# A change to a kernel

A Trainium2 kernel in raw Bass. Each change is traced through the code before it is run; then its result is given, and at the end why.

## The inputs

From the reference program:

~~~python
D_MODEL = 1024
BATCH = 1
SEQ = 1024
DEPTH = 1
DEC_BATCH = 8
DEC_SEQ = 8
PAST_LEN = 8192
PAGE_SIZE = 128
HEAD_DIM = 64
N_HEADS_A = D_MODEL // 128
WIDTH_A = N_HEADS_A * HEAD_DIM
WIDTH_B = D_MODEL - WIDTH_A
MIX_WIDTH = WIDTH_A + WIDTH_B
DILATED_BRANCHES = ((128, 1), (512, 4), (2048, 16))
WIN_MAX = 2048
CONV_WIDTH = 31
D_FF = 2816
N_MEM = 256
N_HEADS_X = 4
HEAD_DIM_X = D_MODEL // N_HEADS_X
EPS = 1e-6
kernel_name = 'hybrid_dilated_conformer_decoder_step'
_drawn_inputs = setup_inputs
def setup_inputs(seed: int = 0) -> dict:
    key = jax.random.key(seed)
    ks = iter(jax.random.split(key, 48))
    nrm = lambda shape, scale: jax.random.normal(next(ks), shape, jnp.float32) * scale
    gain = lambda shape: 1.0 + nrm(shape, 0.02)
    w_buf = min(WIN_MAX, PAST_LEN)
    L = DEPTH
    return {
        'x_prompt': nrm((BATCH, SEQ, D_MODEL), 1.0),
        'x_sample': nrm((DEC_BATCH, DEC_SEQ, D_MODEL), 1.0),
        'mem_prompt': nrm((BATCH, N_MEM, D_MODEL), 1.0),
        'cache_win_k': nrm((L, DEC_BATCH, w_buf, N_HEADS_A, HEAD_DIM), 1.0),
        'cache_win_v': nrm((L, DEC_BATCH, w_buf, N_HEADS_A, HEAD_DIM), 1.0),
        'cache_conv': nrm((L, DEC_BATCH, CONV_WIDTH - 1, WIDTH_B), 0.5),
        'cache_mem_k': nrm((L, DEC_BATCH, N_MEM, N_HEADS_X, HEAD_DIM_X), 1.0),
        'cache_mem_v': nrm((L, DEC_BATCH, N_MEM, N_HEADS_X, HEAD_DIM_X), 1.0),
        'ffn1_norm': gain((L, D_MODEL)),
        'ffn1_gate': nrm((L, D_MODEL, D_FF), D_MODEL ** -0.5),
        'ffn1_up': nrm((L, D_MODEL, D_FF), D_MODEL ** -0.5),
        'ffn1_down': nrm((L, D_FF, D_MODEL), D_FF ** -0.5),
        'mix_norm': gain((L, D_MODEL)),
        'w_in': nrm((L, D_MODEL, 3 * WIDTH_A + 2 * WIDTH_B), D_MODEL ** -0.5),
        'conv_w': nrm((L, CONV_WIDTH, WIDTH_B), CONV_WIDTH ** -0.5),
        'conv_b': nrm((L, WIDTH_B), 0.02),
        'conv_ln_g': gain((L, WIDTH_B)),
        'conv_ln_b': nrm((L, WIDTH_B), 0.02),
        'w_out': nrm((L, MIX_WIDTH, D_MODEL), MIX_WIDTH ** -0.5),
        'xattn_norm': gain((L, D_MODEL)),
        'mem_norm': gain((L, D_MODEL)),
        'w_cq': nrm((L, D_MODEL, N_HEADS_X * HEAD_DIM_X), D_MODEL ** -0.5),
        'w_ck': nrm((L, D_MODEL, N_HEADS_X * HEAD_DIM_X), D_MODEL ** -0.5),
        'w_cv': nrm((L, D_MODEL, N_HEADS_X * HEAD_DIM_X), D_MODEL ** -0.5),
        'w_co': nrm((L, N_HEADS_X * HEAD_DIM_X, D_MODEL), (N_HEADS_X * HEAD_DIM_X) ** -0.5),
        'ffn2_norm': gain((L, D_MODEL)),
        'ffn2_gate': nrm((L, D_MODEL, D_FF), D_MODEL ** -0.5),
        'ffn2_up': nrm((L, D_MODEL, D_FF), D_MODEL ** -0.5),
        'ffn2_down': nrm((L, D_FF, D_MODEL), D_FF ** -0.5),
        'final_norm': gain((D_MODEL,)),
    }
def setup_inputs(seed=0):
    import zlib
    import numpy as np
    out = dict(_drawn_inputs(seed))
    spreads = {}
    factors = {'ffn1_norm': 6.81,
     'mix_norm': 2.694,
     'conv_b': 3.682,
     'conv_ln_g': 50.52,
     'conv_ln_b': 59.304,
     'xattn_norm': 23.089,
     'mem_norm': 8.644,
     'ffn2_norm': 26.368,
     'final_norm': 25.104,
     'cache_win_k': 2.756,
     'cache_win_v': 3.339}
    for name, (base, spread) in spreads.items():
        noise = np.random.default_rng([zlib.crc32(name.encode()), seed]).standard_normal(out[name].shape)
        drawn = base * np.exp(spread * noise) if base else spread * noise
        out[name] = __import__('jax').numpy.asarray(drawn.astype(out[name].dtype))
    for name, factor in factors.items():
        out[name] = (out[name] * factor).astype(out[name].dtype)
    return out
~~~

## The kernel

This version passes the check below. Parts that the changes do not touch are left out, as marked.

~~~python
from collections import defaultdict
from contextlib import ExitStack
import concourse.bass as bass
import numpy as np
from concourse import mybir
F32 = mybir.dt.float32
F32R = mybir.dt.float32r
ALU = mybir.AluOpType
ACT = mybir.ActivationFunctionType
AX = mybir.AxisListType
P = 128
D = 1024
KT = D // P
SEQ, NB, TS = 1024, 8, 8
TSAMP = NB * TS
T = SEQ + TSAMP
CHUNKS = [(0, 384), (384, 384), (768, T - 768)]
NC = len(CHUNKS)
DFF = 2816
FG = DFF // (2 * P)
H, HD = 8, 64
WA = H * HD
CT = WA // P
CONVW = 31
# ... lines 25 to 33 left out
QT = SEQ // P
MT = NMEM // P
SLOTS = 4
# ... lines 37 to 42 left out
DIL = 4
# ... lines 44 to 46 left out
FAR = P // DIL
BW = FAR * (QT - 2) + 2 * P
# ... lines 49 to 77 left out
def decoder_layer(nc, I, O):
    ctx = ExitStack()
    def sem(name):
        return ctx.enter_context(nc.semaphore(name))
    def alloc(stack, name, shape, dt=F32):
        return stack.enter_context(nc.sbuf_tensor(name, shape, dt))
    z = nc.dram_tensor("z_scratch", (20 * P, T), F32).ap()
    zx = nc.dram_tensor("zx_scratch", (KT * P, T), F32).ap()
    mix = nc.dram_tensor("mix_scratch", (KT * P, T), F32).ap()
# ... lines 87 to 92 left out
    ident = alloc(ctx, "ident", [P, P])
    ones = alloc(ctx, "ones", [P, P])
    vecs = alloc(ctx, "vecs", [P, 61])
# ... lines 96 to 98 left out
    V_CB, V_LG, V_LB = 48, 52, 56
# ... lines 100 to 105 left out
    with ExitStack() as g:
# ... lines 107 to 149 left out
        with ExitStack() as f:
            Us = alloc(f, "Us", [P, CT, NB, PAD + TS])
            U = alloc(f, "U", [P, CT, T])
            ya = alloc(f, "ya", [P, CT, T])
            with ExitStack() as q:
                cc_in = alloc(q, "cc_in", [4 * PAD, 2, WA])
            stage3 = alloc(f, "stage3", [P, 2, T])
            with ExitStack() as q:
# ... lines 158 to 160 left out
            with ExitStack() as q:
                tapped = alloc(q, "tapped", [P, 2, CONVW, TSAMP])
            sq_ln = alloc(f, "sq_ln", [P, CT, T - 768])
# ... lines 164 to 166 left out
    with ExitStack() as g:
        ucs = alloc(g, "ucs", [4 * PAD, 3, WA])
    ahead = ExitStack()
    sbias = alloc(ahead, "sbias", [P, NKEY])
    Qall = alloc(ahead, "Qall", [P, CT, TSAMP])
    Kall = alloc(ahead, "Kall", [P, CT, TSAMP])
# ... lines 173 to 195 stand in the diff
        Kc = alloc(g, "Kc", [P, 6, 512])
        Kt = alloc(g, "Kt", [P, CT, SQ * TS])
        Ss = alloc(g, "Ss", [P, NKEY])
        halves = alloc(g, "halves", [P, H * TS])
        sstat = alloc(g, "sstat", [P, 8])
        mix0 = alloc(g, "mix0", [P, MIX0])
        Vw = alloc(g, "Vw", [P, 2, OB + RB, WA])
        oS = alloc(g, "oS", [P, CT, NB, TS])
        PTs = alloc(g, "PTs", [P, HB + 1, P])
        OV = alloc(g, "OV", [P, WA])
    ahead.close()
    with ExitStack() as g:
        xq.append(alloc(g, "xq1", [P, 2, SEQ]))
        xo = alloc(g, "xo", [P, 2, 2, SEQ])
# ... lines 210 to 215 left out
        cq = alloc(g, "cq", [P, KT, TSAMP])
        below = alloc(g, "below", [P, GAP + 2 * KT * T - 6 * SEQ - 4 * KT * NMEM - 6 * NMEM - 20 - KT * (4 * HX * TS + TSAMP)])
# ... lines 218 to 230 left out
    ps = ctx.enter_context(nc.psum_tensor("ps", [P, 8, 512], F32))
# ... lines 232 to 235 left out
    unit_done = sem("unit_done")
    met = sem("met")
    phase_end = sem("phase_end")
    OUT = O
# ... lines 240 to 243 left out
    UNIT = {}
# ... lines 245 to 248 left out
    COL = UNIT
# ... lines 250 to 268 left out
    S = {n: Sems(n) for n in ("st", "mk", "conv", "pa", "sa", "xa", "xs")}
# ... lines 270 to 284 left out
    shared, base = {}, defaultdict(int)
# ... lines 286 to 290 left out
        S[n] = Sems("g", shared, base)
# ... lines 292 to 305 left out
    win_s = {n: OUT[f"new_win_{n}_sample"].rearrange("o b t h e -> (o b t) (h e)") for n in "kv"}
# ... lines 307 to 310 left out
    WN, WP = len(wsteps), len(wsteps) // 2
# ... lines 312 to 388 left out
    def arrive(eng):
        eng.drain().then_inc(phase_end, 1)
    def barrier(eng, n):
        eng.drain().then_inc(phase_end, 1)
        eng.wait_ge(phase_end, 3 * n)
    @block.sync
    def _(sp):
        def load_unit(parity, split_needed, src, dst=None):
            sp.wait_ge(w_split, split_needed)
            sp.dma_start(raw[:, parity] if dst is None else dst, src).then_inc(raw_full[parity], 16)
        def ffn_loads(name, s):
# ... lines 400 to 417 left out
            def rest(i):
# ... lines 419 to 422 left out
                for w in range(2):
                    for q, need in ((2, 5), (3, 6), (0, 0), (1, 7)):
                        if need:
                            sp.wait_ge(s["lo"], i * NS + (lo + NP + 7 * w + need))
                        else:
                            sp.wait_ge(s["mix"], i * 8 + (mix_ + 4 * w + 4))
# ... lines 429 to 475 left out
        for name, c0, n in rows:
# ... lines 477 to 485 left out
        sp.dma_start(cc_in[:], cache_conv).then_inc(S["conv"]["cc_in"], 16)
        sp.wait_ge(N1["lo"], N1.base["lo"] + NP + NS * REST)
        in_loads()
        A, NM = S["pa"], S["nm"]
        def load_pair(i, p):
            for dst, r0 in ((qT, 0), (kTp, CT), (vT, 2 * CT)):
                sp.dma_start(dst[:, p], z[(2 * i + r0 + p) * P:(2 * i + r0 + p + 1) * P, 0:SEQ]
                             ).then_inc(A[f"in{p}"], 16)
# ... lines 494 to 508 stand in the diff
            for p in range(2):
                sp.wait_ge(A["s_full"], i * WN + WP * (p + 1))
                load_pair(i, p)
                sp.wait_ge(A["s_free"], i * (2 * WN) + 2 * WP * (p + 1))
                load_bias(i, p)
        first_loads("w_out")
        B = S["sa"]
        sp.wait_ge(S["conv"]["ucst"], 32)
        sp.dma_start(sbias[:], I["sample_bias"]).then_inc(B["bias"], 16)
        for dst, r0 in ((Qall, 0), (Kall, CT)):
            sp.dma_start(dst[:], z[r0 * P:(r0 + CT) * P, SEQ:T].rearrange("(k p) t -> p k t", p=P)
                         ).then_inc(B["qk_in"], 16)
        def load_rows(dst, n, b, done):
            c = win_c[n][bass.ds(b, 1), :, :].rearrange("b w e -> (b w) e")
            old = c[0:OLD, :].rearrange("(n g s r) e -> n g s (r e)", g=32, s=8, r=2)
            for n_ in range(OB // 2):
                sp.dma_start(dst[:, 2 * n_:2 * n_ + 2, :], old[n_, :, 0:4]).then_inc(done, 16)
            sp.dma_start(dst[:, OB:OB + RB, :], c[OLD:WBUF, :].rearrange("(p r) e -> p r e", r=RB)).then_inc(done, 16)
        def load_keys(b, slot):
            load_rows(Kw[slot], "k", b, B[f"k{slot}"])
        def load_values(b, slot, row):
            sp.wait_ge(B["v_used"], b + 1)
            load_rows(Vw[:, slot], "v", b, B[f"v{slot}"])
            sp.dma_start(Vn[:, slot], win_s["v"][bass.ds(row, TS), :]).then_inc(B[f"v{slot}"], 16)
        load_keys(0, 0)
        sp.wait_ge(phase_end, 3 * 5)
        sp.wait_ge(A["kst"], 32 * (H // 2) + 32)
        for p in range(2):
            sp.wait_ge(A[f"ost{p}"], 16 * (H // 4) + 16)
# ... lines 538 to 551 left out
        sp.wait_ge(B["o_free"], 1 + 2 * NB)
# ... lines 553 to 572 left out
        sp.wait_ge(phase_end, 3 * 8)
# ... lines 574 to 586 left out
        sp.dma_start(cq[:], zx[:, SEQ:T].rearrange("(k p) t -> p k t", p=P)).then_inc(Y["q_in"], 16)
# ... lines 588 to 623 left out
        for t in range(QT + 1):
            n = P if t < QT else TSAMP
            sp.wait_ge(F["tok"], F.base["tok"] + 2 * (t + 1))
            dst = yp[t * P:t * P + n, :] if t < QT else OUT["y_sample"].rearrange("b t d -> (b t) d")
            sp.dma_start(dst, ytok[0:n, t, :]).then_inc(F["out0"], 16)
        sp.wait_ge(F["out0"], F.base["out0"] + 16 * (QT + 1))
    @block.gpsimd
    def _(pool):
        pool.memset(ident[:], 0.0).then_inc(setup_done, 1)
# ... lines 633 to 646 left out
        def ffn_split(name, s):
# ... lines 648 to 652 left out
            for n in range(NP):
                q = n % 4 if n < 8 else (0, 2, 1, 3)[n - 8]
                pool.wait_ge(s[f"in{q}"], s.base[f"in{q}"] + 16 * (n // 4 + 1))
                if n < RING:
                    pool.wait_ge(unit_done, UNIT[name] + n // 2 + 1)
# ... lines 658 to 660 left out
            def rest(i):
# ... lines 662 to 675 left out
                def add(w, j, out, a, b, op):
                    pool.tensor_tensor(out, a, b, op).then_inc(s["mix"], 1)
                    pool.wait_ge(s["mix"], i * 8 + (mix_ + 4 * w + j + 1))
# ... lines 679 to 696 left out
                for n, q in enumerate((0, 2, 1, 3)):
# ... lines 698 to 701 left out
        def col_split(name, n, first=0, hi_here=True):
            u0, c0 = UNIT[name] + first, COL[name] + first
            with pool.Fori(0, n // 4) as i:
                for j in range(4):
# ... lines 706 to 711 left out
                    split(j % 2, i * 32 + 16 * ((u0 + j) // 2 + 1), i * 4 + (u0 + j), unit_hi(j), unit_lo(j),
                          unit_done, i * 4 + (c0 + j + 1), hi_here)
        def sort_classes():
            A = S["pa"]
            for i in range(H // 4):
                for p in range(2):
# ... lines 718 to 730 stand in the diff
        for name, n in plan:
            if name == "w_out":
                sort_classes()
# ... lines 734 to 738 left out
    def _(pe):
        pe.sem_inc(unit_done, SLOTS)
# ... lines 741 to 748 left out
        def norm(s, chunks, sqt):
            for c, (c0, n) in enumerate(chunks):
                for k in range(KT):
                    pe.wait_ge(s["sq"], s.base["sq"] + c * KT + k + 1)
                    pe.matmul(ps[:, 5 + c, 0:n], ones[:], sqt[:, k % 4, 0:n], start=(k == 0),
                              stop=(k == KT - 1)).then_inc(s["summed"], 1)
# ... lines 755 to 861 left out
        def proj(name, s, nunits, chunks, ah, al, h_need, beside_last=None):
            u0 = UNIT[name]
            nc_ = len(chunks)
            def four(i, beside=None):
                for w in range(4):
                    pe.wait_ge(w_split, i * 4 + (u0 + w + 3))
                    for c, (c0, n) in enumerate(chunks):
# ... lines 869 to 876 left out
                        mm.then_inc(s["part"] if c < nc_ - 1 else unit_done, 1)
# ... lines 878 to 886 left out
        def out_proj(name, s, sn):
            u0 = UNIT[name]
            def row_sum(c):
# ... lines 890 to 893 left out
                pe.matmul(ps[:, 5 + c, 0:n], ones[:], sq[:, j % 4, 0:n], start=False, stop=True
                          ).then_inc(sn["summed"], 1)
            for w in range(KT):
                pe.wait_ge(w_split, u0 + w + 3)
                for c, (c0, n) in enumerate(CHUNKS):
# ... lines 899 to 908 left out
                    mm.then_inc(s["part"] if c < NC - 1 else unit_done, 1)
            for c in range(1, NC):
                row_sum(c)
        def query_proj(s):
            u0 = UNIT["w_cq"]
            with pe.Fori(0, KT // 4) as i:
                for c, (c0, n) in enumerate(CHUNKS):
                    for w in range(4):
# ... lines 917 to 924 left out
                        mm.then_inc(s["part"] if c < NC - 1 else unit_done, 1)
        L, Z, C, M = S["load"], S["st"], S["conv"], S["mk"]
# ... lines 927 to 944 left out
        def spread(t):
            n, c = tile_rows(MT + t), t // 3
            pe.wait_ge(Z["diag"], t + 1)
            if t == 0:
                pe.wait_ge(L["vecs"], L.base["vecs"] + 2)
# ... lines 950 to 953 left out
        def kv_unit(u):
# ... lines 955 to 962 left out
            mm.then_inc(unit_done, 1)
        def kv_tokens(j):
# ... lines 965 to 967 left out
            for g_ in range(4):
# ... lines 969 to 974 left out
                mm.then_inc(M["tok_t"], 1)
# ... lines 976 to 1026 left out
        def ln_sums():
            N = S["ln"]
            for c, (c0, w) in enumerate(CHUNKS):
# ... lines 1030 to 1032 left out
                mm.then_inc(N["summed"], 1)
# ... lines 1034 to 1038 left out
        proj("w_in", S["nm"], 20, CHUNKS, hh, hl, lambda c, k: KT * c + k + 1, beside_projection)
        arrive(pe)
        pe.wait_ge(S["ln"]["var"], S["ln"].base["var"] + NC)
        for k in range(CT):
            pe.wait_ge(C["ug"], k + 1)
            pe.transpose(ps[0:PAD, 4 + k, 0:P], U[:, k, SEQ:SEQ + PAD], ident[:])
            for a in range(2):
                mm = pe.transpose(ps[0:120, 4 + k, (a + 1) * P:(a + 2) * P], cct[:, k, a, :], ident[:])
            mm.then_inc(C["ut"], 1)
# ... lines 1048 to 1059 stand in the diff
            def tbank():
                b = 4 + tf[0] % 2
                pe.wait_ge(A["t_free"], i * WT + (tf[0] + 1))
                tf[0] += 1
                return b
            def tokens(src, p, half):
                b = tbank()
                for k in range(4):
                    mm = pe.transpose(ps[:, b, k * P:(k + 1) * P], src[:, p, (4 * half + k) * P:(4 * half + k + 1) * P],
                                      ident[:])
                mm.then_inc(A["t_full"], 1)
            def scores(n):
                p, t = wsteps[n]
                if n % WP == 0:
                    pe.wait_ge(A[f"in{p}"], i * 64 + 64)
                    pe.wait_ge(A["sorted"], i * 6 + (3 * p + 1))
                if t == 2:
                    pe.wait_ge(A["sorted"], i * 6 + (3 * p + 2))
# ... lines 1078 to 1090 stand in the diff
            def turn(n, h):
                p, t = wsteps[n]
                pe.wait_ge(A["e"], i * (2 * WN) + (2 * n + h + 1))
                b = tbank()
                for k, (c, w) in reversed(list(enumerate(sum(blocks(t), [])))):
                    mm = pe.transpose(ps[0:w, b, k * P:(k + 1) * P], Sb[:, n % 2, h, c:c + w], ident[:])
                mm.then_inc(A["t_full"], 1)
# ... lines 1098 to 1105 stand in the diff
                for k in range(len(whole)):
                    for h in range(2):
                        mm = pe.matmul(ps[:, 6 + n % 2, 64 * h:64 * h + 64], PT[:, n % 2, h, len(cuts) + k, :],
                                       vtok[:, p, t + 1 - len(whole) + k, 64 * h:64 * h + 64], start=(k == 0 and h == 0),
                                       stop=(k == len(whole) - 1 and not cuts), skip_group_check=True)
                for k, (c, w) in enumerate(cuts):
                    for h in range(2):
                        for r in range(DIL):
                            mm = pe.matmul(ps[FAR * r:FAR * (r + 1), 6 + n % 2, 64 * h:64 * h + 64],
                                           PT[0:w, n % 2, h, k, FAR * r:FAR * (r + 1)],
# ... lines 1116 to 1121 stand in the diff
                pe.transpose(ps[:, 6 + n % 2, P:2 * P], O2[:, n % 2].rearrange("p h e -> p (h e)"), ident[:]
                             ).then_inc(A["o_full"], 1)
            scores(0)
            for half in range(2):
                tokens(vT, 0, half)
# ... lines 1127 to 1132 stand in the diff
                        if kind == "f":
                            pe.wait_ge(A["sorted"], i * 6 + (3 * p_ + 3))
                        tokens({"f": vc, "v": vT, "k": kTp}[kind], p_, half)
# ... lines 1136 to 1148 left out
        for i in range(NB // SQ):
# ... lines 1150 to 1162 left out
            def scores(q, k):
                if q % 2 == 0 and k == 0:
                    pe.wait_ge(B["q"], i * (2 * H + 1) + H * (q // 2 + 1) + 1)
# ... lines 1166 to 1204 left out
            def turn_output(q):
                pe.wait_ge(B["ov"], i * SQ + (q + 1))
                pe.wait_ge(B["o_free"], i * (2 * SQ) + (2 * q + 1))
# ... lines 1208 to 1238 left out
        for i in range(HX // 2):
# ... lines 1240 to 1254 left out
            def xvalues(n):
                p, t = xsteps[n]
                pe.wait_ge(X["t_free"], i * XN + (n + 3))
                pe.wait_ge(X["o_free"], i * XN + (n + 1))
# ... lines 1259 to 1356 left out
    def _(act):
        def norm(s, chunks, src, sqt, rst, tbt, hit, split=True):
            for what, c, m in norm_order(len(chunks)):
                c0, n = chunks[c]
                if what == "sq":
                    j = c * KT + m
                    if j >= 4:
                        act.wait_ge(s["summed"], s.base["summed"] + j - 3)
# ... lines 1365 to 1372 left out
        def ffn(s):
            pg, pp, ad, sg, prod, hhi = (s.base[n] for n in ("gate", "pp", "part", "sg", "prod", "hhi"))
            pp += 28
            def turned(q):
                act.wait_ge(s["summed"], s.base["summed"] + q + 1)
# ... lines 1378 to 1385 left out
            def silu(j):
# ... lines 1387 to 1389 left out
                act.activation(gated[:, f, c0:c0 + n], ps[:, j % 4, 0:n], ACT.Silu).then_inc(s["sg"], 1)
# ... lines 1391 to 1411 left out
            def halved(i):
                def keep(w, m, dst, bank):
                    for c in range(2):
                        act.wait_ge(s["pp"], i * 28 + (pp + 14 * w + 2 * m + c + 1))
                        act.copy(part(dst, *((0, 0), (1, 1), (1, 0))[m], c), ps[:, bank + c, 0:CW]).then_inc(s["up"], 1)
                def silu_sum(n, f, t):
                    for c in range(2):
                        act.wait_ge(s["part"], i * 12 + (ad + 2 * n + c + 1))
                        act.activation(part(gated, f, t, c), part(gated, f, t, c), ACT.Silu).then_inc(s["sg"], 1)
# ... lines 1421 to 1430 left out
                for c in range(2):
                    act.wait_ge(s["pp"], i * 28 + (pp + 12 + c + 1))
                    act.activation(part(gated, 0, 1, c), ps[:, c, 0:CW], ACT.Silu).then_inc(s["sg"], 1)
# ... lines 1434 to 1442 left out
        def store_proj(name, s, stg, nunits, first, dst):
            with act.Fori(0, nunits // 4) as i:
                for w in range(4):
                    act.wait_ge(s[f"st{w % 2}"], s.base[f"st{w % 2}"] + i * 32 + 16 * (w // 2 + 1))
                    for c, (c0, n) in enumerate(CHUNKS):
# ... lines 1448 to 1450 left out
                        else:
                            act.wait_ge(unit_done, i * 4 + (SLOTS + COL[name] + first + w + 1))
                        act.copy(stg[:, w % 2, c0:c0 + n], ps[:, j % 4, 0:n]).then_inc(s["free"], 1)
                    act.wait_ge(s["free"], s.base["free"] + i * 12 + (4 + NC * (first + w + 1)))
                    act.dma_start(dst[bass.ds(i * (4 * P) + w * P, P), :], stg[:, w % 2, :]
                                  ).then_inc(s[f"st{w % 2}"], 16)
            for w in range(2):
                act.wait_ge(s[f"st{w}"], s.base[f"st{w}"] + 8 * nunits + 16)
        def gate_units(s):
            C = S["conv"]
            with act.Fori(0, CT // 2) as i:
                for w in range(4):
                    k = bass.ds(i * 2 + w // 2, 1)
                    for c, (c0, n) in enumerate(CHUNKS):
# ... lines 1465 to 1467 left out
                        else:
                            act.wait_ge(unit_done, i * 4 + (SLOTS + COL["w_in"] + w + 1))
# ... lines 1470 to 1479 left out
        def tap_samples(k):
            C = S["conv"]
# ... lines 1482 to 1484 left out
            for t in range(CONVW):
                out = tapped[:, k % 2, t, :].rearrange("p (b t) -> p b t", t=TS)
                if t == 0:
                    act.activation(out, Us[:, k, :, t:t + TS], ACT.Identity, scale=taps[:, k, t:t + 1],
                                   bias=vecs[:, V_CB + k:V_CB + k + 1]).then_inc(C["tapped"], 1)
# ... lines 1490 to 1492 left out
        def ln_squares():
            C, N = S["conv"], S["ln"]
            for c, (c0, n) in enumerate(CHUNKS):
                for k in range(CT):
                    act.wait_ge(C["xc"], c * CT + k + 1)
                    act.activation(square_home(c)[:, k, 0:n], ya[:, k, c0:c0 + n], ACT.Square).then_inc(N["sq"], 1)
        def ln_roots():
            C, N = S["conv"], S["ln"]
# ... lines 1501 to 1516 stand in the diff
                act.wait_ge(s[f"st{w % 2}"], s.base[f"st{w % 2}"] + 16 * (u // 2 + 1))
                for c, (c0, n) in enumerate(CHUNKS):
                    if c < NC - 1:
                        act.wait_ge(s["part"], s.base["part"] + 2 * (2 * CT + u) + c + 1)
# ... lines 1521 to 1526 stand in the diff
                    tap_samples(k)
                if u == 3 * CT - 3:
                    ln_squares()
                if u == 3 * CT - 2:
                    ln_roots()
        def split_input(s):
            for c, (c0, n) in enumerate(CHUNKS):
                kn = KT // len(MIX[c])
                for k in range(KT):
                    if k % kn == 0:
                        act.wait_ge(s[MIX[c][k // kn]], s.base[MIX[c][k // kn]] + 16)
                    if s is S["sc"] and c == NC - 1 and k == 0:
# ... lines 1539 to 1541 left out
        def out_norm(s, sn, beside_last=None):
            def square(j):
# ... lines 1544 to 1548 left out
                dst = sums[:, c, 0:n] if w == 0 else sq[:, j % 4, 0:n]
                act.activation(dst, x[:, w, c0:c0 + n], ACT.Square).then_inc(sn["sq"], 1)
# ... lines 1551 to 1553 left out
            for what, c, k in tail_order():
# ... lines 1555 to 1557 left out
                elif what == "root":
                    act.wait_ge(sn["summed"], sn.base["summed"] + c + 1)
# ... lines 1560 to 1567 left out
        def copy_queries(i, c):
            s, (c0, n) = S["nx"], CHUNKS[c]
            for w in range(4):
# ... lines 1571 to 1574 left out
                else:
                    act.wait_ge(unit_done, i * 4 + SLOTS + COL["w_cq"] + w + 1)
# ... lines 1577 to 1586 left out
        for w in range(2):
            act.sem_inc(S["nm"][f"st{w}"], 16)
# ... lines 1589 to 1605 left out
        def kv_out(u):
            act.wait_ge(unit_done, SLOTS + u + 1)
# ... lines 1608 to 1611 left out
        def kv_tokens(j):
            if j == 1:
                act.wait_ge(M["kvst"], 16)
            for g_ in range(4):
                t, h = divmod(g_, 2)
                act.wait_ge(M["tok_t"], 4 * j + g_ + 1)
# ... lines 1618 to 1658 left out
        norm(S["nm"], CHUNKS, x, sq3, rs3, tb3, hh)
        gate_units(S["nm"])
        store_units(S["nm"])
        arrive(act)
        C = S["conv"]
# ... lines 1664 to 1667 left out
                     ).then_inc(C["ucs"], 1)
        act.wait_ge(C["ucs"], 2 * CT)
        act.dma_start(new_conv_p, ucs[0:PAD, 0, :]).then_inc(C["ucst"], 16)
# ... lines 1671 to 1682 stand in the diff
            tf = [0]
            def evac(dst):
                act.wait_ge(A["t_full"], i * WT + (tf[0] + 1))
                nb = dst.shape[1]
                act.copy(dst, ps[:, 4 + tf[0] % 2, 0:nb * P].rearrange("p (k c) -> p k c", c=P)
                         ).then_inc(A["t_free"], 1)
                tf[0] += 1
            def tokens(kind, p, half):
                if kind == "v" and half == 0:
                    act.wait_ge(A["kst"], i * 64 + (32 + 32 * p))
                dst = {"f": vfar[:, p], "v": vtok[:, p], "k": ktok}[kind]
                evac(dst[:, 4 * half:4 * half + 4, :])
                if half == 1 and kind != "f":
                    act.wait_ge(A["t_free"], i * WT + (tf[0] + 2))
                    act.dma_start(win_p[kind][:, :, bass.ds(i * (2 * P) + p * P, P)], dst[:]).then_inc(A["kst"], 16)
            def exp(n, h):
                p, t = wsteps[n]
                act.wait_ge(A["s_free"], i * (2 * WN) + (2 * WN + 2 * n + h + 1))
                w = far(t) + near(t)
                act.activation(Sb[:, n % 2, h, 0:w], Sb[:, n % 2, h, 0:w], ACT.Exp, bias=stat[:, n % 4, 0, h:h + 1],
                               scale=-1.0, accum_out=stat[:, n % 4, 1, h:h + 1]).then_inc(A["e"], 1)
# ... lines 1704 to 1716 stand in the diff
                        continue
                    if n >= 2 and h == 0 and c == 0:
                        act.wait_ge(A["v_full"], i * WN + (n - 1))
# ... lines 1720 to 1722 left out
                if n == WP + 2:
                    store(0)
            store(1)
        act.wait_ge(A["tokst"], 32)
# ... lines 1727 to 1770 left out
        for i in range(HX // 2):
# ... lines 1772 to 1775 left out
            def xstore(p):
                act.wait_ge(X["o_free"], i * XN + (2 + QT * (p + 1)))
# ... lines 1778 to 1838 left out
    def _(dve):
        def norm(s, chunks, src, sqt, rst, tbt, gain, hit, lot, split=True):
# ... lines 1841 to 1846 left out
            for what, c, m in norm_order(len(chunks)):
                c0, n = chunks[c]
                if what == "var":
                    dve.wait_ge(s["summed"], s.base["summed"] + KT * (c + 1))
# ... lines 1851 to 1868 left out
        def ffn(s, sn, beside_last=None):
# ... lines 1870 to 1884 left out
            def differences(k):
# ... lines 1886 to 1890 left out
                for c in range(2):
# ... lines 1892 to 1896 left out
                    dve.tensor_tensor(a[c], a[c], l12(c), ALU.subtract).then_inc(s["summed"], 1)
                for c in range(2):
# ... lines 1899 to 1903 left out
                    dve.tensor_tensor(b[c], b[c], l11(c), ALU.add).then_inc(s["summed"], 1)
                    low(6 * k + c, tl[:, 0, k, c * CW:(c + 1) * CW], a[c], th[:, 0, k, c * CW:(c + 1) * CW])
                for c in range(2):
# ... lines 1907 to 1910 left out
                    dve.tensor_tensor(a[c], a[c], l21(c), ALU.add).then_inc(s["summed"], 1)
# ... lines 1912 to 1914 left out
            def last_difference(n):
# ... lines 1916 to 1925 left out
                dve.tensor_tensor(out, out, l11, ALU.subtract).then_inc(s["summed"], 1)
# ... lines 1927 to 1978 left out
            def halved(i, beside=None):
                def summed(w, n, out, bank, kept):
# ... lines 1981 to 2026 left out
        def add_proj(name, s, sn, gain):
            split_input(s)
            arrive(dve)
            def add(j):
# ... lines 2031 to 2034 left out
                else:
                    dve.wait_ge(unit_done, SLOTS + COL[name] + w + 1)
# ... lines 2037 to 2081 left out
        dve.sem_inc(S["pa"]["o_free"], 2)
        for p in range(2):
            dve.sem_inc(S["pa"][f"ost{p}"], 16)
        L, Z, C, N1 = S["load"], S["st"], S["conv"], S["n1"]
# ... lines 2086 to 2134 left out
        for t in range(QT + 1):
# ... lines 2136 to 2140 left out
            if t == 5:
                dve.wait_ge(L["vecs_t"], L.base["vecs_t"] + 1)
                dve.tensor_copy(vecs[:, 0:60], ps[:, 7, 0:60]).then_inc(L["vecs"], 1)
                dve.tensor_copy(taps[:], ps[:, 7, 64:64 + CT * CONVW].rearrange("p (k t) -> p k t", t=CONVW)
                                ).then_inc(L["vecs"], 1)
        inverse(MT + QT)
        dve.wait_ge(L["vecs"], L.base["vecs"] + 2)
# ... lines 2148 to 2167 left out
        for what, k, t in conv_order():
            if what == "sum":
                sum_samples(k)
            elif what == "glu":
                dve.wait_ge(S["nm"]["free"], S["nm"].base["free"] + 4 + 2 * NC * (k + 1))
# ... lines 2173 to 2177 left out
            else:
                bank = 4 + 2 * (k % 2)
                acc = ps[:, bank:bank + 2, :].rearrange("p b c -> p (b c)")
                src, dst, w = U[:, k, t:t + SEQ], acc if t < CONVW - 1 else ya[:, k, 0:SEQ], taps[:, k, t:t + 1]
# ... lines 2182 to 2190 left out
        for c, (c0, n) in enumerate(CHUNKS):
# ... lines 2192 to 2194 left out
            dve.tensor_scalar(mu[:, c % 2, 0:n], ps[:, LNB[c], 0:n], 1.0 / WA, None, ALU.mult).then_inc(C["mu"], 1)
            dve.wait_ge(C["mu"], c + 1)
            for k in range(CT):
                dve.tensor_tensor(ya[:, k, c0:c0 + n], ya[:, k, c0:c0 + n], mu[:, c % 2, 0:n], ALU.subtract
# ... lines 2199 to 2203 left out
        for c, (c0, n) in enumerate(CHUNKS):
            dve.wait_ge(N["summed"], N.base["summed"] + c + 1)
            dve.tensor_scalar(mrs[:, c, 0:n], ps[:, LNB[c], 0:n], 1.0 / WA, EPS, ALU.mult, ALU.add
                              ).then_inc(N["var"], 1)
        for c, (c0, n) in enumerate(CHUNKS):
# ... lines 2209 to 2211 left out
            for k in range(CT):
                dve.scalar_tensor_tensor(out=ya[:, k, c0:c0 + n], in0=ya[:, k, c0:c0 + n],
                                         scalar=vecs[:, V_LG + k:V_LG + k + 1], in1=mrs[:, c, 0:n], op0=ALU.mult,
                                         op1=ALU.mult).then_inc(C["ln"], 1)
        arrive(dve)
        arrive(dve)
        dve.wait_ge(C["ut"], CT)
        A = S["pa"]
# ... lines 2220 to 2228 stand in the diff
                w = far(t) + near(t)
                if n % WP == 0 and h == 0:
                    dve.wait_ge(A[f"in{p}"], i * 64 + 64)
# ... lines 2232 to 2234 left out
                dve.tensor_tensor_reduce(out=Sb[:, n % 2, h, 0:w], in0=ps[:, 2 * h + n % 2, 0:w],
                                         in1=pb[:, p, h, BW - w:BW],
                                         scale=-0.125, scalar=3.0e38, op0=ALU.add, op1=ALU.min,
                                         accum_out=stat[:, n % 4, 0, h:h + 1]).then_inc(A["s_free"], 1)
            def normalise(n):
                dve.wait_ge(A["e"], i * (2 * WN) + (2 * n + 2))
                dve.reciprocal(stat[:, n % 4, 2, :], stat[:, n % 4, 1, :]).then_inc(A["r"], 1)
                dve.wait_ge(A["r"], i * WN + (n + 1))
                dve.wait_ge(A["v_full"], i * WN + (n + 1))
                dve.tensor_tensor(O2[:, n % 2], ps[:, 6 + n % 2, 0:P].rearrange("p (h e) -> p h e", e=HD),
                                  stat[:, n % 4, 2, :].unsqueeze(2).to_broadcast([P, 2, HD]), ALU.mult
                                  ).then_inc(A["scaled"], 1)
            def output(n):
# ... lines 2248 to 2253 stand in the diff
            for h in range(2):
                mask(0, h)
            for n in range(WN):
# ... lines 2257 to 2262 stand in the diff
                    normalise(n - 1)
            output(WN - 2)
            normalise(WN - 1)
            output(WN - 1)
        arrive(dve)
        B = S["sa"]
        dve.sem_inc(B["t_freed"], 1)
        dve.sem_inc(B["o_free"], 1)
        dve.sem_inc(B["s_free"], 2)
        dve.tensor_tensor(halves[:], ident[:, 0:64], ident[:, 64:P], ALU.add).then_inc(B["qz"], 1)
        dve.wait_ge(B["bias"], 16)
        dve.wait_ge(B["qk_in"], 32)
        for i in range(NB // SQ):
            def queries(q):
                dve.wait_ge(B["s_full"], i * SQ + (q + 2))
                for h in range(H):
# ... lines 2279 to 2290 left out
            def swap(dst, src, need):
                for half in range(2):
                    dve.tensor_copy(sstat[64 * half:64 * half + 64, dst:dst + 1],
                                    sstat[64 - 64 * half:128 - 64 * half, src:src + 1]).then_inc(B["mx"], 1)
# ... lines 2295 to 2313 left out
            def output(q):
                dve.wait_ge(B["ot"], i * SQ + (q + 1))
                for hf in range(2):
                    rows_ = slice(64 * hf, 64 * hf + 64)
                    src = ps[rows_, 7, 0:CT * 80].rearrange("p (k c) -> p k c", c=80)[:, :, hf * TS:(hf + 1) * TS]
                    dve.tensor_copy(oS[rows_, :, bass.ds(i * SQ + q, 1), :].rearrange("p k o t -> p k (o t)"), src
                                    ).then_inc(B["o_free"], 1)
# ... lines 2321 to 2349 left out
        dve.sem_inc(X["o_free"], 2)
        for p in range(2):
            dve.sem_inc(X[f"ost{p}"], 16)
        for i in range(HX // 2):
# ... lines 2354 to 2365 left out
            def xout(n):
# ... lines 2367 to 2370 left out
                dve.tensor_copy(xo[:, p, :, t * P:(t + 1) * P], ps[:, 4 + n % 2, 0:2 * P]
                                .rearrange("p (k c) -> p k c", c=P)).then_inc(X["o_free"], 1)
# ... lines 2373 to 2400 left out
        for i in range(2):
# ... lines 2402 to 2423 left out
            for h in range(HX):
                src = ps[:, 6 + h // 2, (h % 2) * 2 * P:(h % 2 + 1) * 2 * P].rearrange("p (k b c) -> p k b c", k=2, b=4)
                dst = mixin[:, NC - 1, 2 * h:2 * h + 2, SEQ - 768 + 32 * i:SEQ - 768 + 32 * i + 32]
# ... lines 2427 to 2482 left out
~~~

## The check

Each version is built for the chip and then run in the instruction-level simulator with its race detector on. The run must end, and the outputs must be finite and agree with the reference within bounds. A version can fail by a data race, a semaphore race, a deadlock, NaN or inf, wrong values, a read of memory that it has not written, or a refusal by the build. The simulator fills memory that was never written with NaN and refuses most reads of bytes that still belong to an earlier tile.

## Change 1, to the kernel above

~~~diff
--- before.py
+++ after.py
@@ -173,23 +173,26 @@
     Kw = [alloc(ahead, "Kw0", [P, OB + RB, WA])]
     Qc = alloc(ahead, "Qc", [P, 2, CT, H * TS])
     with ExitStack() as g:
-        qT = alloc(g, "qT", [P, 2, SEQ])
-        kTp = alloc(g, "kTp", [P, 2, SEQ])
-        vT = alloc(g, "vT", [P, 2, SEQ])
-        pb = alloc(g, "pb", [P, 2, 2, BW])
-        ks = alloc(g, "ks", [P, 2, CT, TSAMP])
-        kvs = alloc(g, "kvs", [TSAMP, 2, WA])
-        qs = alloc(g, "qs", [P, 2, SEQ])
         Sb = alloc(g, "Sb", [P, 2, 2, BW])
         kc = alloc(g, "kc", [P, 2, SEQ])
         vc = alloc(g, "vc", [P, 2, SEQ])
         PT = alloc(g, "PT", [P, 2, 2, 4, P])
+        ktok = alloc(g, "ktok", [P, QT, P])
+        O2 = alloc(g, "O2", [P, 2, 2, HD])
+        stat = alloc(g, "stat", [P, 4, 3, 2])
+        alloc(g, "below_qs", [P, 480])
+        qs = alloc(g, "qs", [P, 2, SEQ])
+        alloc(g, "below_qkvb", [P, 192])
+        qkvb = alloc(g, "qkvb", [P, 2, CT, T])
+        qT, kTp, vT = (qkvb[:, :, j, 0:SEQ] for j in range(3))
+        pb = qkvb[:, :, 3, 0:2 * BW].rearrange("p a (h n) -> p a h n", h=2)
+        with ExitStack() as q:
+            alloc(q, "before_ks", [P, SEQ])
+            ks = alloc(q, "ks", [P, CT, 2, TSAMP])
+            kvs = alloc(q, "kvs", [P, WA])
+        oT = alloc(g, "oT", [P, 2, SEQ])
         vtok = alloc(g, "vtok", [P, 2, QT, P])
         vfar = alloc(g, "vfar", [P, 2, QT, P])
-        ktok = alloc(g, "ktok", [P, QT, P])
-        oT = alloc(g, "oT", [P, 2, SEQ])
-        stat = alloc(g, "stat", [P, 4, 3, 2])
-        O2 = alloc(g, "O2", [P, 2, 2, HD])
     with ExitStack() as g:
         Kw.append(alloc(g, "Kw1", [P, OB + RB, WA]))
         Vn = alloc(g, "Vn", [TS, 2, WA])
@@ -494,15 +497,16 @@
         def load_bias(i, p):
             sp.dma_start(pb[:, p], I["prompt_bias"][4 * i + 2 * p:4 * i + 2 * p + 2, :, :].rearrange("h p n -> p h n")
                          ).then_inc(A[f"in{p}"], 16)
-        sp.wait_ge(unit_done, SLOTS + COL["w_out"])
+        sp.wait_ge(S["ln"]["summed"], S["ln"].base["summed"] + NC)
         load_bias(0, 0)
         sp.wait_ge(NM["st0"], NM.base["st0"] + 16 + 16 * (CT + 1))
         load_pair(0, 0)
         for w in range(2):
             sp.wait_ge(NM[f"st{w}"], NM.base[f"st{w}"] + 16 + 8 * 3 * CT)
         for a in range(2):
-            sp.dma_start(ks[:, a], z[(1 + a) * CT * P:(2 + a) * CT * P, SEQ:T].rearrange("(k p) t -> p k t", p=P)
+            sp.dma_start(ks[:, :, a, :], z[(1 + a) * CT * P:(2 + a) * CT * P, SEQ:T].rearrange("(k p) t -> p k t", p=P)
                          ).then_inc(A["tok_in"], 16)
+        sp.wait_ge(S["conv"]["obst"], 16 * NC)
         load_pair(0, 1)
         load_bias(0, 1)
         for i in range(1, H // 4):
@@ -718,13 +722,11 @@
                     pool.wait_ge(A[f"in{p}"], i * 64 + 64)
                     pool.wait_ge(S["conv"]["ug"], CT)
                     pool.sem_inc(met, 1)
-                    pool.tensor_copy(qs[:, p].rearrange("c (t r j) -> c t r j", r=DIL, j=FAR),
+                    pool.tensor_copy(qs[:, 1 - p].rearrange("c (t r j) -> c t r j", r=DIL, j=FAR),
                                      qT[:, p].rearrange("c (t j r) -> c t r j", r=DIL, j=FAR)).then_inc(A["sorted"], 1)
                     for src, dst in ((kTp, kc), (vT, vc)):
                         if p == 0 and dst is kc:
-                            pool.wait_ge(phase_end, 3 * 4)
-                        if p == 0 and dst is vc:
-                            pool.wait_ge(S["conv"]["obst"], 16 * NC)
+                            pool.wait_ge(unit_done, SLOTS + COL["w_out"])
                             pool.sem_inc(met, 1)
                         pool.tensor_copy(dst[:, p].rearrange("c (r s) -> c r s", r=DIL),
                                          src[:, p].rearrange("c (s r) -> c r s", r=DIL)).then_inc(A["sorted"], 1)
@@ -1048,12 +1050,7 @@
         arrive(pe)
         A = S["pa"]
         pe.wait_ge(S["nm"]["free"], S["nm"].base["free"] + 4 + 20 * NC)
-        pe.wait_ge(A["tok_in"], 32)
         pe.wait_ge(C["ucs"], 2 * CT)
-        for a in range(2):
-            for k in range(CT):
-                mm = pe.transpose(ps[0:TSAMP, 6 + a, k * P:(k + 1) * P], ks[:, a, k, :], ident[:])
-            mm.then_inc(A["tok_t"], 1)
         for i in range(H // 4):
             tf = [0]
             upto = {}
@@ -1078,13 +1075,13 @@
                 pe.wait_ge(A["s_free"], i * (2 * WN) + (2 * WN + 2 * n - 2))
                 for h in range(2):
                     mm = pe.matmul(ps[:, 2 * h + n % 2, far(t):far(t) + near(t)],
-                                   qs[64 * h:64 * h + 64, p, t * P:(t + 1) * P],
+                                   qs[64 * h:64 * h + 64, 1 - p, t * P:(t + 1) * P],
                                    kTp[64 * h:64 * h + 64, p, (t + 1) * P - near(t):(t + 1) * P], start=True, stop=True)
                 if far(t):
                     for r in range(DIL):
                         for h in range(2):
                             mm = pe.matmul(ps[FAR * r:FAR * (r + 1), 2 * h + n % 2, 0:far(t)],
-                                           qs[64 * h:64 * h + 64, p, t * P + FAR * r:t * P + FAR * (r + 1)],
+                                           qs[64 * h:64 * h + 64, 1 - p, t * P + FAR * r:t * P + FAR * (r + 1)],
                                            kc[64 * h:64 * h + 64, p, r * (SEQ // DIL):r * (SEQ // DIL) + far(t)],
                                            start=True, stop=True)
                 mm.then_inc(A["s_full"], 1)
@@ -1098,8 +1095,8 @@
                 upto[n] = tf[0]
             def values(n):
                 p, t = wsteps[n]
-                if i == 0 and n == 0:
-                    pe.wait_ge(A["tok_e"], 2)
+                if i == 0 and n == 3:
+                    pe.wait_ge(A["tok_e"], 1)
                 pe.wait_ge(A["t_free"], i * WT + (upto[n] + 2))
                 pe.wait_ge(A["o_free"], i * WN + (n + 1))
                 cuts, whole = blocks(t)
@@ -1116,6 +1113,12 @@
                                            vfar[0:w, p, 2 * r + k, 64 * h:64 * h + 64], start=False,
                                            stop=(k == len(cuts) - 1), skip_group_check=True)
                 mm.then_inc(A["v_full"], 1)
+            def sample_tokens():
+                pe.wait_ge(A["tok_in"], 32)
+                pe.wait_ge(A["o_free"], 4)
+                for k in range(CT):
+                    mm = pe.transpose(ps[:, 7, k * P:(k + 1) * P], ks[:, k].rearrange("p a t -> p (a t)"), ident[:])
+                mm.then_inc(A["tok_t"], 1)
             def turn_output(n):
                 pe.wait_ge(A["scaled"], i * WN + (n + 1))
                 pe.sem_inc(met, 1)
@@ -1127,6 +1130,8 @@
             for n in range(WN):
                 if n + 1 < WN:
                     scores(n + 1)
+                if i == 0 and n == 4:
+                    sample_tokens()
                 for kind, p_, half in turns(n):
                     if kind != "p":
                         pe.wait_ge(A[f"in{p_}"], i * 64 + 64)
@@ -1501,16 +1506,16 @@
             for c, (c0, w) in enumerate(CHUNKS):
                 act.wait_ge(N["var"], N.base["var"] + c + 1)
                 act.activation(mrs[:, c, 0:w], mrs[:, c, 0:w], ACT.Sqrt).then_inc(N["std"], 1)
-        def ln_end():
+        def ln_end(c):
             C = S["conv"]
-            for c, (c0, n) in enumerate(CHUNKS):
-                for k in range(CT):
-                    act.wait_ge(C["ln"], CT * c + k + 1)
-                    act.activation(ya[:, k, c0:c0 + n], ya[:, k, c0:c0 + n], ACT.Silu,
-                                   bias=vecs[:, V_LB + k:V_LB + k + 1]).then_inc(C["ob"], 1)
-                act.wait_ge(C["ob"], CT * (c + 1))
-                act.dma_start(mix[CT * P:KT * P, c0:c0 + n].rearrange("(k p) t -> p k t", p=P), ya[:, :, c0:c0 + n]
-                              ).then_inc(C["obst"], 16)
+            c0, n = CHUNKS[c]
+            for k in range(CT):
+                act.wait_ge(C["ln"], CT * c + k + 1)
+                act.activation(ya[:, k, c0:c0 + n], ya[:, k, c0:c0 + n], ACT.Silu,
+                               bias=vecs[:, V_LB + k:V_LB + k + 1]).then_inc(C["ob"], 1)
+            act.wait_ge(C["ob"], CT * (c + 1))
+            act.dma_start(mix[CT * P:KT * P, c0:c0 + n].rearrange("(k p) t -> p k t", p=P), ya[:, :, c0:c0 + n]
+                          ).then_inc(C["obst"], 16)
         def store_units(s):
             for u in range(3 * CT):
                 w = u % 4
@@ -1521,6 +1526,8 @@
                     else:
                         act.wait_ge(unit_done, SLOTS + COL["w_in"] + 2 * CT + u + 1)
                     act.copy(stage3[:, w % 2, c0:c0 + n], ps[:, (w * NC + c) % 4, 0:n]).then_inc(s["free"], 1)
+                    if u == 3 * CT - 1 and c < NC - 1:
+                        ln_end(c)
                 act.wait_ge(s["free"], s.base["free"] + 4 + NC * (2 * CT + u + 1))
                 act.dma_start(z[u * P:(u + 1) * P, :], stage3[:, w % 2, :]).then_inc(s[f"st{w % 2}"], 16)
                 for k in {0: [0], 1: [1], 4: [2], 5: [3]}.get(u, []):
@@ -1671,12 +1678,7 @@
         act.dma_start(new_conv_s, ucs[:, 1:3, :]).then_inc(C["ucst"], 16)
         A = S["pa"]
         act.sem_inc(A["t_free"], 2)
-        ln_end()
-        act.wait_ge(A["tok_e"], 2)
-        act.dma_start(win_s["k"], kvs[:, 0, :]).then_inc(A["tokst"], 16)
-        act.dma_start(win_s["v"], kvs[:, 1, :]).then_inc(A["tokst"], 16)
-        for w in range(2):
-            act.wait_ge(S["nm"][f"st{w}"], S["nm"].base[f"st{w}"] + 8 * 3 * CT + 16)
+        ln_end(NC - 1)
         arrive(act)
         act.sem_inc(A["kst"], 32)
         for i in range(H // 4):
@@ -1704,13 +1706,19 @@
             def store(p):
                 act.wait_ge(A["o_free"], i * WN + (2 + WP * (p + 1)))
                 act.dma_start(mix[bass.ds(i * (2 * P) + p * P, P), 0:SEQ], oT[:, p]).then_inc(A[f"ost{p}"], 16)
+            for half in range(2):
+                tokens("v", 0, half)
             exp(0, 0)
             exp(0, 1)
-            act.wait_ge(C["obst"], 16 * NC)
-            for half in range(2):
-                tokens("v", 0, half)
+            if i == 0:
+                for w in range(2):
+                    act.wait_ge(S["nm"][f"st{w}"], S["nm"].base[f"st{w}"] + 8 * 3 * CT + 16)
             for n in range(WN):
                 p, t = wsteps[n]
+                if i == 0 and n == 6:
+                    act.wait_ge(A["tok_e"], 1)
+                    act.dma_start(win_s["k"], kvs[0:TSAMP, :]).then_inc(A["tokst"], 16)
+                    act.dma_start(win_s["v"], kvs[TSAMP:2 * TSAMP, :]).then_inc(A["tokst"], 16)
                 for kind, h, c in turns(n):
                     if kind != "p":
                         tokens(kind, h, c)
@@ -2220,9 +2228,6 @@
         dve.wait_ge(unit_done, SLOTS + COL["w_out"])
         dve.memset(Qc[:], 0.0).then_inc(S["sa"]["qz"], 1)
         dve.wait_ge(S["sa"]["qz"], 1)
-        for a in range(2):
-            dve.wait_ge(A["tok_t"], a + 1)
-            dve.tensor_copy(kvs[:, a, :], ps[0:TSAMP, 6 + a, :]).then_inc(A["tok_e"], 1)
         for i in range(H // 4):
             def mask(n, h):
                 p, t = wsteps[n]
@@ -2248,6 +2253,8 @@
                 p, t = wsteps[n]
                 if n % WP == 0:
                     dve.wait_ge(A[f"ost{p}"], i * 16 + 16)
+                if i == 0 and n == WP:
+                    dve.wait_ge(A["tokst"], 32)
                 dve.wait_ge(A["o_full"], i * WN + (n + 1))
                 dve.tensor_copy(oT[:, p, t * P:(t + 1) * P].rearrange("c (j r) -> c r j", r=DIL),
                                 ps[:, 6 + n % 2, P:2 * P].rearrange("c (r j) -> c r j", r=DIL)).then_inc(A["o_free"], 1)
@@ -2257,6 +2264,9 @@
                 if n + 1 < WN:
                     for h in range(2):
                         mask(n + 1, h)
+                if i == 0 and n == 4:
+                    dve.wait_ge(A["tok_t"], 1)
+                    dve.tensor_copy(kvs[:], ps[:, 7, :]).then_inc(A["tok_e"], 1)
                 if n >= 2:
                     output(n - 2)
                 if n >= 1:
~~~

### Trace

1. Diff, in order.
- Allocation: `qT`, `kTp`, `vT`, `pb` become views of `qkvb`. `ks`/`kvs` sit in a nested stack under `oT`, `vtok` and `vfar` follow `oT`, and `qs` sits between pads.
- SP: `load_bias(0, 0)` waits on LN `summed`, `ks` is loaded as [k, a], and an `obst` wait precedes `load_pair(0, 1)`.
- Pool: `qs` uses slot 1-p, and one `unit_done` wait replaces `phase_end` and `obst`.
- PE: the two-bank sample transposes become `sample_tokens` in bank 7 at n == 4, and `values(3)` waits on `tok_e`.
- ACT: `ln_end(c)` is spread over the last store unit; the v tokens move ahead of `exp`; the `st` waits move behind them; the k/v stores move to n == 6.
- DVE: `kvs` copy at n == 4, and a `tokst` wait before output WP.

2. Layout around `qkvb`. `Us` is 4*8*38*4 = 4864 B (PAD is 30), and U and ya are 4*1088*4 = 17408 B each, adjacent. `qkvb` is 34816 B, exactly U plus ya. The pad below it is 768 B and `qs[:, 1]` is 4096 B, together 4864 B, exactly `Us`. The lower bases are left out, but these sizes match when `qkvb[:, 0]` is U and `qkvb[:, 1]` is ya.

3. Does loading p = 0 overwrite a live U? PE still transposes `U[:, k, SEQ:SEQ + PAD]`, columns 1024..1053. The views use columns 0:1024 of each row of 1088, and `pb` uses 0:896 of row 3. The columns are disjoint. Convolution and LN squares are finished once `summed` has NC increments; `load_pair(0, 0)` follows that wait on SP.

4. Does `qs[:, 1]` overwrite a live `Us`? Pool waits for in0 to reach 64: three pair loads plus the bias. The bias was issued after LN `summed`, which follows the sample sums read out of `tapped`. Closed by `pool.wait_ge(A[f"in{p}"], i * 64 + 64)` together with `pool.wait_ge(S["conv"]["ug"], CT)`. PE reads `qs` with 1-p in both matmuls, consistent with the writer.

5. ya and p = 1: `sp.wait_ge(S["conv"]["obst"], 16 * NC)` stands before `load_pair(0, 1)`. The three `ln_end` calls are c = 0 and 1 inside unit 11 and `ln_end(NC - 1)` later, so `obst` gets 48. ACT waits on `ln` from DVE, whose LN work depends on squares issued at u = 9 and roots at u = 10, both before u = 11. No cycle shows there.

6. Storage behind ya. `stage3` [P, 2, 1088] takes 8704 B right after ya. In the new group `before_ks` is 0..4096, `ks` is 4096..6144 and `kvs` 6144..8192, relative to the end of ya. `oT` is 0..8192, so `oT[:, 1]` covers exactly `ks` and `kvs`. `vtok` is 8192..16384, with `vtok[:, 0]` at 8192..12288.

7. `oT` against the sample tokens. Output n < WP writes `oT[:, 0]`, 0..4096, free of `ks`. The first output of p = 1 is n == WP, and DVE waits there for `tokst` 32, both stores of `kvs`; `tok_e` precedes those stores and `tok_t` precedes it. The `ks` load waits for all st0 and st1 stores of `stage3`. Closed.

8. Bank 7. `sample_tokens` waits for `o_free` 4: DVE's initial 2 plus outputs 0 and 1, so `turn_output(1)` has been read out. `values(3)`, the next user, waits for `tok_e` 1. DVE reaches output(1) at n = 3, then `tok_t` at n = 4. The PE calls of `values` and `turn_output` lie in left-out lines 1136 to 1148; the printed lines show no cycle. The transpose of [128, 2*64] yields k tokens in partitions 0..63 and v in 64..127, as the stores slice them.

9. `vtok[:, 0]` against `stage3`. `stage3[:, 1]` occupies 4352..8704. `vtok[:, 0, 0:4]` occupies 8192..10240. The overlap is 8192..8704, columns 960..1087 of `stage3[:, 1]`. Question: has the last store from that slot finished before `vtok` is written?

10. The store is `act.dma_start(z[u * P:(u + 1) * P, :], stage3[:, w % 2, :])` for u = 11, w = 3. The wait at the head of u = 11 asks for st1 base + 16*(5 + 1) = base + 96: the initial 16 and five stores (u = 1, 3, 5, 7, 9). The sixth completes at base + 112.

11. The new ACT order is `ln_end(NC - 1)`, `arrive(act)`, `act.sem_inc(A["kst"], 32)`, then `tokens("v", 0, half)`, the two `exp`, and only then the wait for base + 8*12 + 16 = base + 112. Before the change that wait stood before `arrive`. The evacuation's own waits are `kst` 32, given by ACT itself, and `t_full` 1.

12. Does `t_full` bring st1 along indirectly? PE's transposes follow `scores(0)`, which needs in0 64 and `sorted`. SP gave in0 after LN `summed` and st0 base + 16 + 16*5, i.e. five slot-0 stores through u = 8. SP waits for full st0/st1 only after `load_pair(0, 0)`, and that reaches PE through `tok_in` at n = 4. Pool's `unit_done` is PE progress. `ln_end` and `arrive` wait on compute or drain the engine, neither being the DMA's semaphore. The LN work and `ucs` do not depend on the u = 11 store either.

13. Could queue position order it? The writer is an ACT compute instruction and the reader a DMA issued earlier by ACT. The Trainium skill's DMA page says that the order available to a kernel is the completion semaphore. Issue order therefore does not protect the source bytes, and no printed chain orders the DMA read of columns 960..1087 before the first `act.copy` into `vtok[:, 0]`.

14. Remaining places. `vc` and `kc` now wait on `unit_done` for the end of the w_in projection; the lower storage cannot be fully placed because lines 107 to 149 are left out. `vtok[:, 0]` also lies over `tapped` and `sq_ln`, both consumed before LN `summed`, which is behind in0. The `unit_done` change also drops `phase_end` 12, but PE's last projection unit is what reads the operands there.

15. Weighing. The bank 7 insertion closes on printed waits apart from unseen call positions, and the `oT` overlay closes on `tokst`. The early v-token evacuation overlaps 512 B per partition of an unfinished store's source, with its wait placed two `exp` calls too late. In time the store probably finishes earlier, so values would be right, but a race detector looks for ordering. The forecast is a data race, depending on the alignment deduced in step 2.

Verdict before the run: it fails with a data race (chance of passing: 23 in 100).

### Result

The version failed with a data race.

~~~text
RaceCondition: Single-core race (core 0)
WRITE(vtok) without proper synchronization with prior op READ(stage3) that updates g_st1 to 112, but this WRITE only waited on g_st1 >= 96. The prior op is SDMA packets on HWDGE queue of Activation (qActDynamicHW) engines 0,1,2,3,4,5,6,7,8,9,10,11,12,13,14,15 (#16 on engine 0).
Prior Instruction I-11672 : ACT DMACopy wait:S[g_free]>=64 out=[dt.float32@z_scratch_set+1531904:[[1088, 128], [1, 1088]]] in=[dt.float32@stage3_set+1088:[[2176, 128], [1, 1088]]] queue=qActDynamicHW mode=Copy oob_is_err=True cce_op=AluOpType.bypass single_packet=False ant_dge_precooked=True  update:S[g_st1]+=16
Current Instruction I-11704 : ACT TensorCopy wait:S[pa_t_full]>=1 out=[dt.float32@vtok_set:[[2048, 128], [1, 512]]] in=[dt.float32@ps_set+2048:[[4096, 128], [1, 512]]]  update:S[pa_t_free]++1
~~~

## Trying a fix

Steps 9 to 11 found it: I-11672 is unit 11's store, which raises `g_st1` to 112; I-11704 is the first `vtok` copy, ordered only after 96. The base is therefore 0. The full `st` waits must precede `tokens("v", 0, half)`.

~~~diff
--- before.py
+++ after.py
@@ -1707,11 +1707,11 @@
                 act.wait_ge(A["o_free"], i * WN + (2 + WP * (p + 1)))
                 act.dma_start(mix[bass.ds(i * (2 * P) + p * P, P), 0:SEQ], oT[:, p]).then_inc(A[f"ost{p}"], 16)
+            if i == 0:
+                for w in range(2):
+                    act.wait_ge(S["nm"][f"st{w}"], S["nm"].base[f"st{w}"] + 8 * 3 * CT + 16)
             for half in range(2):
                 tokens("v", 0, half)
             exp(0, 0)
             exp(0, 1)
-            if i == 0:
-                for w in range(2):
-                    act.wait_ge(S["nm"][f"st{w}"], S["nm"].base[f"st{w}"] + 8 * 3 * CT + 16)
             for n in range(WN):
                 p, t = wsteps[n]
~~~

ACT now observes both store semaphores at base + 112 before its first write to `vtok`, so the read of `stage3[:, 1]` is finished. The six stores per slot are already issued and depend on nothing later, so the wait adds no cycle. No count or address changes. The remaining risk is a second fault behind this one, in the bank 7 sample transposes, the early Pool copies or an overlay whose base lies in left-out lines; most of these close on printed waits. Chance of passing: 80 in 100.

The patched version failed with a data race.

~~~text
RaceCondition: Single-core race (core 0)
WRITE(Kc) without proper synchronization with prior op READ(ktok) that updates pa_kst to 160, but this WRITE only waited on pa_kst >= 128. The prior op is SDMA packets on HWDGE queue of Activation (qActDynamicHW) engines 0,1,2,3,4,5,6,7,8,9,10,11,12,13,14,15 (#31 on engine 0).
Prior Instruction I-12003 : ACT DMACopy wait:S[pa_t_free]>=76 out=[dt.float32@out_new_win_k_prompt_set+384:[[512, 128], [65536, 8], [1, 128]]] in=[dt.float32@ktok_set:[[1024, 128], [128, 8], [1, 128]]] queue=qActDynamicHW mode=Copy oob_is_err=True cce_op=AluOpType.bypass single_packet=False ant_dge_precooked=True  update:S[pa_kst]+=16
Current Instruction I-14799 : DVE TensorCopy wait:S[sa_t_full]>=4 out=[dt.float32@Kc_set+1536:[[3072, 128], [1, 512]]] in=[dt.float32@ps_set+512:[[4096, 128], [1, 512]]]  update:S[sa_t_freed]++1
~~~

### A second try, on top of the first

The first fault is gone; another it hid shows. Prior I-12003 is the last `ktok` store, raising `pa_kst` to 160: 32 initially plus eight stores. Current I-14799 writes `Kc` on DVE with only 128 observed, the count ACT's last v evacuation awaits (64 + 32 + 32). The change moved `ktok` down behind `PT`, at bytes 31744..35840 of the group; `Kc` likely starts near 24576, so its slot 3 meets `ktok`. SP alone waits for 160, and nothing passes that to DVE before this copy. DVE must wait for `kst` 160, and ACT gets the same wait in case it also evacuates key transposes. The last stores of the moved `oT` raise `ost0` and `ost1` to 48, seen only by SP. Waits at the start of the sample phase keep the new layout.

~~~diff
--- before.py
+++ after.py
@@ -1732,4 +1732,7 @@
                     store(0)
             store(1)
+        act.wait_ge(A["kst"], 32 * (H // 2) + 32)
+        for p in range(2):
+            act.wait_ge(A[f"ost{p}"], 16 * (H // 4) + 16)
         act.wait_ge(A["tokst"], 32)
         act.wait_ge(C["ucst"], 32)
@@ -2277,4 +2280,7 @@
         arrive(dve)
         B = S["sa"]
+        dve.wait_ge(A["kst"], 32 * (H // 2) + 32)
+        for p in range(2):
+            dve.wait_ge(A[f"ost{p}"], 16 * (H // 4) + 16)
         dve.sem_inc(B["t_freed"], 1)
         dve.sem_inc(B["o_free"], 1)
~~~

Both engines that can write SBUF from the new phase's PSUM results now observe `kst` at 160 and both `ost` at 48, the totals SP already uses, before any such write. All these stores are issued by ACT without needing anything from the sample phase, so no cycle arises. No space or count changes. The risk left is a further overlay of the new layout in left-out lines, such as a writer on Pool or a later load. Chance of passing: 73 in 100.

The patched version passed the check.

The run confirms that the added waits remove the second race with the first gone; the patched version was not run on a chip. It cures both faults but orders more than shown necessary, with ACT's waits and both `ost` waits, and the address of `Kc` rests on left-out lines. For `vtok`, `st1` alone could move; the `st0` wait could stay behind both `exp` calls.

## Why change 1 failed

The rule, from the message and the DMA page of the Trainium skill, is that the full completion semaphore shows that a DMA is done; issue order on ACT does not. Formerly the full store waits stood before `arrive(act)`, ahead of every v token evacuation. A chip could store v tokens in the last columns of those 128 `z` rows, the sample columns among them. How often is not run.

The second fault follows the same rule across engines and across a phase boundary. SP's wait for all token stores protects the loads that SP issues, but not a compute write by DVE into bytes that such a store still reads. DVE's own wait for the full count, or a chain that carries it, orders that write. Before the change `ktok` lay after `vfar`, near the end of its group, and the move down brought it under a buffer that DVE fills early.

The trace in hindsight. Steps 9 to 13 decided the first fault and hold. The result also settles, for that pair, step 2's doubt about the layout behind `ya`. Step 2's placement of U and `ya` under `qkvb` rested on left-out bases, and step 8's call positions on left-out PE lines. Step 14's reason for dropping `phase_end` 12 was a guess that no message tests directly; the patched version leaves those parts of the change in place and passes. The trace did not check the next group's buffers against the moved `ktok`, and the first try's forecast only allowed for some further overlay. The second run showed that fault, which the first race had hidden because the run stopped there. Step 15's remark that the store probably finishes earlier is not run.

To carry over. When a change moves a buffer onto or under the source of a DMA, or moves a completion wait later, compare the byte ranges to the end of the source, in the next group of buffers too, and check that the engine that writes first has the last store's full semaphore count, by its own wait or through a chain.
